# A change to a kernel

A Trainium2 kernel in Tile. Each change is traced through the code before it is run; then its result is given, and at the end why.

## The inputs

From the reference program:

~~~python
D_MODEL = 1024
BATCH = 1
SEQ = 1024
DEPTH = 1
DEC_BATCH = 8
DEC_SEQ = 1
PAST_LEN = 8192
PAGE_SIZE = 128
SB_HEADS = 8
SB_HEAD_DIM = 64
SB_WIDTH = SB_HEADS * SB_HEAD_DIM
SB_BLOCK = 128
SB_BIAS_INIT = -8.0
GLA_HEADS = 4
GLA_HEAD_K = 64
GLA_HEAD_V = 128
GLA_K_WIDTH = GLA_HEADS * GLA_HEAD_K
GLA_V_WIDTH = GLA_HEADS * GLA_HEAD_V
GLA_GATE_RANK = 16
GLA_TAU = 16.0
GLA_CHUNK = 64
D_FF = 4 * D_MODEL
ALPHA = (2.0 * DEPTH) ** 0.25
BETA = (8.0 * DEPTH) ** -0.25
LN_EPS = 1e-5
GN_EPS = 1e-6
IN_SPLITS = (SB_WIDTH, SB_WIDTH, SB_WIDTH, GLA_K_WIDTH, GLA_K_WIDTH, GLA_V_WIDTH, GLA_V_WIDTH,
             GLA_GATE_RANK, D_MODEL, D_MODEL)
N_IN = 3 * SB_WIDTH + 2 * GLA_K_WIDTH + 2 * GLA_V_WIDTH + GLA_GATE_RANK + 2 * D_MODEL
kernel_name = "stickbreak_gla_deepnorm_adaln_step"
_first_inputs = setup_inputs
_narrow_inputs = setup_inputs
~~~

## The kernel

This version passes the check below. Parts that the changes do not touch are left out, as marked.

~~~python
import heapq
from contextlib import ExitStack
import numpy as np
import concourse.bass as bass
import concourse.tile as tile
from concourse import mybir
from concourse._compat import with_exitstack
F32 = mybir.dt.float32
F32R = mybir.dt.float32r
I32 = mybir.dt.int32
U8 = mybir.dt.uint8
AF = mybir.ActivationFunctionType
ALU = mybir.AluOpType
AX = mybir.AxisListType
PSUM = bass.MemoryType.PSUM
P = 128
D = 1024
T = 1024
NB = 8
HS = 8
DFF = 4096
ALPHA = 2.0 ** 0.25
LN_EPS = 1e-5
GN_EPS = 1e-6
C_Q, C_K, C_V = 0, 512, 1024
C_GQ, C_GK, C_GV, C_GR, C_GL = 1536, 1792, 2048, 2560, 3072
C_BA, C_BB = 3088, 4112
ADA_LAG, SLAG = 16.0, 3.0
K_PACE, K_LAG, V_LAG = 8.5, 4.0, 9.0
A_LAG, A_PACE, B_LAG, SG_MAX = 8.0, 2.0, 3.0, 5
N_HK, N_MID, N_RAW, N_W, N_KV = 8, 10, 3, 3, 3
class Flow:
    def __init__(self):
        self.t, self.q, self.n = 0.0, [], 0
    def spawn(self, gen, lag=0.0):
        heapq.heappush(self.q, (self.t + lag, self.n, gen, None))
        self.n += 1
    def one(self):
        due, n, gen, cond = heapq.heappop(self.q)
        self.t = max(self.t, due)
        if cond is not None and not cond():
            heapq.heappush(self.q, (self.t + 0.5, n, gen, cond))
            return
        w = next(gen, "end")
        if w != "end":
            lag, cond = (0.0, w) if callable(w) else (w or 0.0, None)
            heapq.heappush(self.q, (self.t + lag, n, gen, cond))
    def due(self, budget=1.5):
        until = self.t + budget
        polled = 0
        while self.q and self.q[0][0] <= min(self.t, until) and polled < 40:
            polled += 1
            self.one()
    def run(self, streams):
        wait = [None] * len(streams)
        idle = 0
        def ready(x):
            w = wait[x]
            return w is None or (w() if callable(w) else self.t >= w)
        while streams:
            for x in range(len(streams)):
                if ready(x):
                    break
            else:
                times = [w for w in wait if w is not None and not callable(w)]
                if times and (not self.q or self.q[0][0] > min(times)):
                    self.t = max(self.t, min(times))
                    continue
                idle += 1
                assert self.q and idle < 100000, "nothing left that could go on"
                self.one()
                continue
# ... lines 73 to 78 left out
            if w == "end":
                del streams[x], wait[x]
            else:
                wait[x] = w if callable(w) else self.t + w
            self.due()
    def drain(self):
        while self.q:
            self.one()
@with_exitstack
def tile_trunk_step(ctx: ExitStack, tc: tile.TileContext, i: dict, o: dict):
    nc = tc.nc
    V, S, G, E = nc.vector, nc.scalar, nc.gpsimd, nc.tensor
    cp = ctx.enter_context(tc.tile_pool(name="cp", bufs=1))
    sb = ctx.enter_context(tc.tile_pool(name="sb", bufs=1))
    ps = ctx.enter_context(tc.tile_pool(name="ps", bufs=1, space=PSUM))
    def hk(shape, name, dt=F32):
        return sb.tile(list(shape), dt, tag="hk", name=name, bufs=N_HK)
    def mid(shape, name, dt=F32):
        return sb.tile(list(shape), dt, tag="mid", name=name, bufs=N_MID)
    def fa(shape, name, dt=F32):
        return sb.tile(list(shape), dt, tag="fa", name=name, bufs=8)
    def b1(name):
        return sb.tile([P, 512], F32R, tag="b1", name=name, bufs=16)
    def b2(name):
        return sb.tile([P, 512], F32R, tag="b2", name=name, bufs=16)
    def small(shape, name, dt=F32):
        return sb.tile(list(shape), dt, tag="small", name=name, bufs=5)
    def lns(shape, name):
        return sb.tile(list(shape), F32, tag="lns", name=name, bufs=10)
    def raw(shape, name):
        return sb.tile(list(shape), F32, tag="raw", name=name, bufs=N_RAW)
    def kvt(shape, name):
        return sb.tile(list(shape), F32, tag="kv", name=name, bufs=N_KV)
    def dk(shape, name):
        return sb.tile(list(shape), F32, tag="dk", name=name, bufs=4)
    def p_mm(shape=(P, 512), name="pmm"):
        return ps.tile(list(shape), F32, tag="mm", name=name, bufs=2)
    def p_z(shape=(P, 512), name="pz"):
        return ps.tile(list(shape), F32, tag="z", name=name, bufs=2)
    def p_big(x, shape=(P, 512), name="pbig"):
        return (p_mm, p_z)[x % 2](shape, name)
    def p_tr(shape=(P, 512), name="ptr"):
        return ps.tile(list(shape), F32, tag="tr", name=name, bufs=2)
    flow = Flow()
    def mm(out, lhsT, rhs, start, stop, **kw):
        n = 1
        for x in out.shape[1:]:
            n *= x
        passes, m = (1, 128) if lhsT.dtype == F32R else (4, max(32, out.shape[0]))
        flow.t += max(0.03, n * passes / 2400.0 * (m / 128.0 if m < 128 else 1.0))
        return E.matmul(out, lhsT, rhs, start=start, stop=stop, **kw)
    def turn(out, in_, idn):
        flow.t += 0.11
        E.transpose(out, in_, idn)
    x_p = i["x_prompt"][0]
    x_s = i["x_sample"].rearrange("b t d -> (b t) d")
    w_ada, w_in = i["w_ada"][0], i["w_in"][0]
    w_up = (i["w_up_a"][0], i["w_up_b"][0])
    w_o, w_ff1, w_ff2 = i["w_o"][0], i["w_ff1"][0], i["w_ff2"][0]
    ck = i["cache_k"].rearrange("l n (g r) h d -> (l n g) (r h d)", r=4)
    cv = i["cache_v"].rearrange("l n (g r) h d -> (l n g) (r h d)", r=4)
    st0 = i["state_gla"][0]
    y_p = o["y_prompt"][0]
    y_s = o["y_sample"].rearrange("b t d -> (b t) d")
    nk_p = o["new_k_prompt"][0, 0].rearrange("t h d -> t (h d)")
    nv_p = o["new_v_prompt"][0, 0].rearrange("t h d -> t (h d)")
    ns_p = o["new_state_prompt"][0, 0]
    nk_s = o["new_k_sample"][0].rearrange("b t h d -> (b t) (h d)")
# ... lines 147 to 156 left out
    ident = cp.tile([P, P], F32, name="ident")
    G.memset(ident, 0.0)
    G.affine_select(ident, ident, [[-1, P]], ALU.not_equal, 1.0, base=0, channel_multiplier=1)
    sel = cp.tile([P, 8], F32, name="sel")
# ... lines 161 to 164 left out
    for c in range(2):
        t = cp.tile([P, 8], F32, name=f"sel2_{c}")
        V.tensor_tensor(t, ident[:, 32 * c : 32 * c + 8], ident[:, 64 + 32 * c : 72 + 32 * c], ALU.add)
        sel2.append(t)
    ones = cp.tile([P, P], F32, name="ones")
    V.memset(ones, 1.0)
    eps_ln = cp.tile([P, 1], F32, name="eps_ln")
    V.memset(eps_ln, LN_EPS)
    eps_gn = cp.tile([P, 1], F32, name="eps_gn")
    V.memset(eps_gn, GN_EPS)
    zcol = cp.tile([P, 1], F32, name="zcol")
    V.memset(zcol, 0.0)
    tri = cp.tile([P, P], F32, name="tri")
    G.memset(tri, 1.0)
    G.affine_select(tri, tri, [[-1, P]], ALU.is_gt, 0.0, base=0, channel_multiplier=1)
    invm = cp.tile([P, P], F32, name="invm")
# ... lines 181 to 185 left out
    gmask = cp.tile([P, 4, P], U8, name="gmask")
# ... lines 187 to 194 left out
    hmask = cp.tile([P, 512], U8, name="hmask")
    V.tensor_copy(hmask, hm_f)
    nat = cp.tile([P, 512], F32, name="nat")
# ... lines 198 to 203 left out
    bias_b = cp.tile([P, HS], F32, name="bias_b")
    nc.scalar.dma_start(bias_b, i["sb_bias"][0].partition_broadcast(P))
    nbias_b = cp.tile([P, HS], F32, name="nbias_b")
    V.tensor_scalar(nbias_b, bias_b, -1.0, None, ALU.mult)
    bias_c = cp.tile([P, 2], F32, name="bias_c")
# ... lines 209 to 211 left out
    gnorm = cp.tile([P, 1], F32, name="gnorm")
    nc.scalar.dma_start(gnorm, i["gla_norm_g"].rearrange("o (p u) -> (o p) u", u=1))
    bgla = cp.tile([P, 2], F32, name="bgla")
    nc.scalar.dma_start(bgla, i["b_gla_g"].rearrange("o (c p) -> (o p) c", p=P))
    wg2 = cp.tile([P, 256], F32, name="wg2")
    for q in range(4):
        nc.scalar.dma_start(wg2[32 * q : 32 * q + 16], i["w_gla_g2"][0])
    idx = cp.tile([P, NB * 16], I32, name="idx")
# ... lines 220 to 224 left out
    pid = cp.tile([P, 1], I32, name="pid")
# ... lines 226 to 229 left out
    def ln_stats(xs, n):
        st = lns([P, 2, 6], "st")
        for h in range(2):
            V.bn_stats(st[:n, h, :], xs[h][:n])
        mv = lns([P, 2], "mv")
        V.bn_aggr(mv[:n], st[:n].rearrange("p a b -> p (a b)"))
        rs = lns([P, 1], "rs")
        S.activation(rs[:n], mv[:n, 1:2], AF.Sqrt, bias=eps_ln[:n])
        V.reciprocal(rs[:n], rs[:n])
        return mv[:n, 0:1], rs[:n]
    def normed(dst, xs, n):
        mu, rs = ln_stats(xs, n)
        for h in range(2):
            V.tensor_scalar(dst[h][:n], xs[h][:n], mu, rs, ALU.subtract, ALU.mult)
    def split(src, hi, lo, eng=None):
        S.activation(hi, src, AF.Copy)
        (eng or G).tensor_tensor(lo, src, hi.bitcast(F32), ALU.subtract)
    def load_split(src_ap, a, b, name):
        r = raw([P, a, b], name)
        nc.sync.dma_start(r, src_ap)
        h = sb.tile([P, a, b], F32R, tag="whi", name=name + "h", bufs=N_W)
        lo = sb.tile([P, a, b], F32R, tag="wlo", name=name + "l", bufs=N_W)
        split(r, h, lo)
        return r, h, lo
    def w_cols(w, c0, n):
        return w[:, c0 : c0 + n].rearrange("(k p) c -> p k c", p=P)
    cT = cp.tile([P, 8, 32], F32, name="cT")
    V.memset(cT, 0.0)
    c9 = raw([9, D], "c9")
    nc.sync.dma_start(c9[0:1], i["c_prompt"])
    nc.sync.dma_start(c9[1:9], i["c_sample"])
    S.activation(c9, c9, AF.Silu)
    pt = p_tr([P, 8, 16], "pcT")
    for k in range(8):
        turn(pt[:, k, 0:9], c9[:, P * k : P * k + P], ident[0:9, 0:9])
    V.tensor_copy(cT[:, :, 0:9], pt[:, :, 0:9])
    done = set()
    adaT = cp.tile([P, 3, 4, 4, 9], F32, name="adaT")
    VEC = {"sh1": (0, 0), "sc1": (0, 2), "gt1": (1, 0), "sh2": (1, 2), "sc2": (2, 0), "gt2": (2, 2)}
    def ada_col(vec, k):
        g, j0 = VEC[vec]
        return adaT[:, g, k % 4, j0 + k // 4, 0:1]
    def ada_smp(vec):
        g, j0 = VEC[vec]
        return adaT[:, g, :, j0 : j0 + 2, 1:9].rearrange("p c j r -> p j c r")
    ada_acc = cp.tile([P, 512], F32, name="ada_acc")
    def ada(g):
        for j in range(4):
            c0 = 2048 * g + 512 * j
            nc.scalar.dma_start(ada_acc[32 * j : 32 * j + 32], i["b_ada"][0, c0 : c0 + 512].partition_broadcast(32))
        pa = p_mm(name="pa") if g == 0 else None
        for k in range(8):
            r = kvt([P, 2048], "ra")
            nc.sync.dma_start(r, w_ada[P * k : P * k + P, 2048 * g : 2048 * g + 2048])
            if g:
                yield ADA_LAG
                pa = p_tr(name="pa")
            for j in range(4):
                mm(
                    pa[32 * j : 32 * j + 32], cT[:, k, :], r[:, 512 * j : 512 * j + 512],
                    start=g > 0 or k == 0, stop=g > 0 or k == 7,
                )
            if g or k == 7:
                V.tensor_tensor(ada_acc, ada_acc, pa, ALU.add)
            if g:
                yield ADA_LAG
        adn = ada_acc
        pt = p_tr([P, 4, P], "pada")
# ... lines 298 to 303 left out
        if g in (0, 2):
            j0 = 2 if g == 0 else 0
            V.tensor_scalar(adaT[:, g, :, j0 : j0 + 2, :], adaT[:, g, :, j0 : j0 + 2, :], 1.0, None, ALU.add)
        if g in (1, 2):
            j0 = 0 if g == 1 else 2
            for j in range(2):
                jj = j0 + j
# ... lines 311 to 315 left out
    hsT = cp.tile([P, 8, 32], F32, name="hsT")
    V.memset(hsT, 0.0)
    def transposed(xts, evac):
        for k in range(8):
            pt = p_tr([P, 4, P], "pT")
            for t in range(4):
                turn(pt[:, t, :], xts[t][k // 4][:, P * (k % 4) : P * (k % 4) + P], ident)
            evac(k, pt.rearrange("p a b -> p (a b)"))
    def sample_T(xs, scale, shift, dst):
        pt = p_tr([P, 8, 8], "psT")
        for k in range(8):
            turn(pt[:, k, :], xs[k // 4][0:8, P * (k % 4) : P * (k % 4) + P], ident[0:8, 0:8])
        t = small([P, 2, 4, 8], "tsT")
        V.tensor_tensor(t, pt.rearrange("p (j c) r -> p j c r", j=2), scale, ALU.mult)
        V.tensor_tensor(dst[:, :, 0:8].rearrange("p (j c) r -> p j c r", j=2), t, shift, ALU.add)
    xnT = []
    ada0 = ada(0)
    for n in range(2):
        xts = []
        for t in range(4):
# ... lines 336 to 338 left out
            xw = sb.tile([P, D], F32, tag=("whi", "wlo")[t % 2], name="xw", bufs=N_W)
# ... lines 340 to 344 left out
        def evac(k, p, xk=xk):
            S.activation(xk[k], p, AF.Copy)
# ... lines 347 to 354 left out
    for n in range(2):
        for k in range(8):
            t = xnT[n][k]
            V.tensor_scalar(t, t, ada_col("sc1", k), ada_col("sh1", k), ALU.mult, ALU.add)
            split(t, hhi[k][n], hlo[k][n], V if n == 0 or k % 2 else G)
    sT = cp.tile([P, 41, 8], F32, name="sT")
    def proj_T(w, c, n):
        p = p_mm()
        m = c.stop - c.start
        for k in range(8):
            mm(p[:m], w[0][:, k, c], hhi[k][n], start=k == 0, stop=False)
            mm(p[:m], w[1][:, k, c], hhi[k][n], start=False, stop=False)
            mm(p[:m], w[0][:, k, c], hlo[k][n], start=False, stop=k == 7)
            if k % 2 and k < 7:
                yield
        return p[:m]
    def smp(r, n, slot, nat=None):
# ... lines 372 to 378 left out
        def rest():
            if slot is not None:
                p2 = p_tr([P, 8], "ps2")
                mm(p2[:n, 0:8], part[:, :n], sel, start=True, stop=True)
                S.activation(sT[:n, slot, :], p2[:n, 0:8], AF.Copy)
                done.add(("sT", slot))
            if nat is not None:
                p3 = p_tr([8, P], "ps3")
                mm(p3[:, :n], sel, part[:, :n], start=True, stop=True)
                nat(p3[:, :n])
            yield 0.0
        flow.spawn(rest(), SLAG)
    def nat_proj(c0, out, scr, nat, slot=None):
        def sums(part, cc):
            p3 = p_tr([8, 256], "ps3n")
            mm(p3, sel, part, start=True, stop=True)
            V.tensor_copy(nat[:, 256 * cc : 256 * cc + 256], p3)
            if slot is not None:
                p2 = p_tr([P, 2, 8], "pgv")
                for c in range(2):
                    mm(p2[:, c, :], part[:, P * c : P * c + P], sel, start=True, stop=True)
                V.tensor_copy(sT[:, slot + 2 * cc : slot + 2 * cc + 2, :], p2)
            done.add(("nats", c0, cc))
            yield 0.0
        for cc in range(2):
            c1 = c0 + 256 * cc
            ws = []
            pn = p_tr([P, 256], "pns")
            for kk in range(2):
                r, h, lo = load_split(
                    w_in[512 * kk : 512 * kk + 512, c1 : c1 + 256].rearrange("(k p) c -> p k c", p=P), 4, 256, "wn"
                )
                for k in range(4):
                    mm(pn[32 * k : 32 * k + 32], hsT[:, 4 * kk + k, :], r[:, k, :], start=kk == 0, stop=kk == 1)
                ws.append((h, lo))
            part = hk([P, 256], "partn")
            S.activation(part, pn, AF.Copy)
            flow.spawn(sums(part, cc), SLAG)
            for t in range(8):
                n, c = t // 4, slice(P * (t % 4), P * (t % 4) + P)
                p = p_big(t, [P, 256])
                for k in range(8):
                    h, lo = ws[k // 4]
                    mm(p, hhi[k][n][:, c], h[:, k % 4, :], start=k == 0, stop=False)
                    mm(p, hhi[k][n][:, c], lo[:, k % 4, :], start=False, stop=False)
                    mm(p, hlo[k][n][:, c], h[:, k % 4, :], start=False, stop=k == 7)
                    if k == 3:
                        yield
                vt = hk([P, 256], "vnat")
                S.activation(vt, p, AF.Copy)
                if out is not None:
                    nc.scalar.dma_start(out[P * t : P * t + P, 256 * cc : 256 * cc + 256], vt)
                nc.scalar.dma_start(scr[n][cc][P * (t % 4) : P * (t % 4) + P, :], vt)
                yield
            done.add(("nat", c0, cc))
# ... lines 434 to 436 left out
        def to_q(p, c=c):
            S.activation(q_nat[:, P * c : P * c + P], p, AF.Copy)
            done.add(("q", c))
        smp(r, P, None, to_q)
    osT = cp.tile([P, 4, 32], F32, name="osT")
    V.memset(osT, 0.0)
    def gather(src, b, j, name):
        t = kvt([P, 2048], name)
        G.indirect_dma_start(t, None, src, bass.IndirectOffsetOnAxis(ap=idx[:, 16 * b + j : 16 * b + j + 1], axis=0))
        return t
    def k_task():
        yield lambda: all(("q", c) in done for c in range(4))
        for b in range(NB):
# ... lines 450 to 452 left out
            qb = ps.tile([P, 512], F32, tag="qb", name="qb", bufs=1)
# ... lines 454 to 459 left out
    def k_dot(j, z, qb, kt):
        k3 = kt.rearrange("p (r c) -> p r c", c=512)
        V.tensor_tensor(k3, k3, qb[:, None, :].to_broadcast([P, 4, 512]), ALU.mult)
        V.tensor_reduce(z[:, :, :, j], kt.rearrange("p (r h d) -> p r h d", r=4, h=8), AX.X, ALU.add)
        yield 0.0
    def k_post(b, z):
# ... lines 466 to 493 left out
        col = sb.tile([P, 1], F32, tag="col", name="ccol", bufs=2)
# ... lines 495 to 504 left out
    def v_task(b, wT):
        if b:
            yield lambda: ("v", b - 1) in done
        va = ps.tile([P, 512], F32, tag="va", name="va", bufs=1)
        V.memset(va, 0.0)
        left = [16]
        def product(j, vt):
            for r in range(4):
                mm(
                    va[32 * r : 32 * r + 8], wT[:, r, j, :], vt[:, 512 * r : 512 * r + 512],
                    start=j == 0, stop=j == 15,
                )
            left[0] -= 1
            yield 0.0
        for j in range(16):
            vt = gather(cv, b, j, "vt")
            flow.spawn(product(j, vt), V_LAG)
            yield K_PACE if b < NB - 1 else 0.6 * K_PACE
        yield lambda: left[0] == 0
        done.add(("v", b))
        vz = hk([P, 512], "vz")
        V.memset(vz, 0.0)
        V.copy_predicated(vz, hmask, va)
        yield 5.0
        po = p_tr([P, 4], "posT")
        for c in range(4):
            mm(po[:, c : c + 1], vz[:, P * c : P * c + P], ones[:, 0:1], start=True, stop=True)
        V.tensor_copy(osT[:, :, b], po)
        if b == NB - 1:
            done.add("decode")
    def attn_block(hp, h2, t, qT, kT):
        h = 2 * hp + h2
        rg = slice(64 * h2, 64 * h2 + 64)
        n = P * (t + 1)
        outs = {}
        later = None
        for s0 in range(512 * ((n - 1) // 512), -1, -512):
            w = min(512, n - s0)
            sg, kp = hk([P, 512], "sg"), hk([P, 512], "kp")
            pz = p_z()
            mm(pz[:, :w], qT[t // 4][rg, P * (t % 4) : P * (t % 4) + P], kT[s0 // 512][rg, :w], start=True, stop=True)
            S.activation(sg[:, :w], pz[:, :w], AF.Sigmoid, bias=bias_b[:, h : h + 1], scale=0.125)
            S.activation(kp[:, :w], pz[:, :w], AF.Sigmoid, bias=nbias_b[:, h : h + 1], scale=-0.125)
            if later is None:
                G.tensor_tensor(sg[:, w - P : w], sg[:, w - P : w], tri, ALU.mult)
                G.tensor_tensor(kp[:, w - P : w], kp[:, w - P : w], tri, ALU.mult)
                G.tensor_tensor(kp[:, w - P : w], kp[:, w - P : w], invm, ALU.add)
            init = 1.0 if later is None else later[:, 0:1]
            V.tensor_tensor_scan(
                kp[:, 0:w][:, ::-1], kp[:, 0:w][:, ::-1], zcol.to_broadcast([P, w]), init, ALU.mult, ALU.max
            )
            V.tensor_tensor(sg[:, 0 : w - 1], sg[:, 0 : w - 1], kp[:, 1:w], ALU.mult)
# ... lines 557 to 561 left out
    def attn_proj(hp):
# ... lines 563 to 567 left out
        for n in range(2):
            p = yield from proj_T(ws["q"][1:], slice(0, P), n)
            S.activation(qT[n], p, AF.Copy)
            yield
        def to_k(p):
            k_n = small([8, P], "k_n")
            S.activation(k_n, p, AF.Copy)
            nc.scalar.dma_start(nk_s[:, P * hp : P * hp + P], k_n)
        smp(ws["k"][0], P, None, to_k)
        for n in range(2):
            p = yield from proj_T(ws["k"][1:], slice(0, P), n)
            S.activation(kT[n], p, AF.Copy)
            yield
        def k_out():
            for n in range(2):
                pt = p_tr([P, 4, P], "pkn")
                for t in range(4):
                    turn(pt[:, t, :], kT[n][:, P * t : P * t + P], ident)
                kn = hk([P, 4, P], "kn")
                S.activation(kn, pt, AF.Copy)
                nc.scalar.dma_start(
                    nk_p[512 * n : 512 * n + 512, P * hp : P * hp + P].rearrange("(t p) c -> p t c", p=P), kn
                )
                yield 2.0
            done.add(("k_out", hp))
        flow.spawn(k_out(), 4.0)
        flow.spawn(attn_task(hp, qT, kT), 4.0)
    live = [0]
    def attn_task(hp, qT, kT):
        yield lambda: ("nat", C_V, hp // 2) in done
        vp = [mid([P, 4, P], f"vp{x}") for x in range(2)]
        for x in range(2):
            c0 = P * (hp % 2)
            nc.sync.dma_start(vp[x], d_v[x][hp // 2][:, c0 : c0 + P].rearrange("(t p) c -> p t c", p=P))
        for t in range(8):
            ob = small([P, P], "ob")
            for h2 in range(2):
                need = t // 4 + 1
                yield lambda: live[0] + need <= SG_MAX
                live[0] += need
                ats = attn_block(hp, h2, t, qT, kT)
                flow.spawn(attn_back(hp, t, h2, ats, vp, ob, need), A_LAG + 1.5 * need)
                yield A_PACE
    def attn_back(hp, t, h2, ats, vp, ob, need):
        for ent in ats.values():
            sg, _, w = ent
            pt = p_tr([P, 4, P], "paT")
            for b in range(w // P):
                turn(pt[:, b, :], sg[:, P * b : P * b + P], ident)
            at = fa([P, 4, P], "at")
            S.activation(at[:, : w // P], pt[:, : w // P], AF.Copy)
            ent[1] = at
            yield 0.4
        live[0] -= need
        yield B_LAG
        po = p_z([P, P], "po")
        rg = slice(64 * h2, 64 * h2 + 64)
        for s in range(t + 1):
            mm(
                po[rg, :], vp[s // 4][:, s % 4, rg], ats[512 * (s // 4)][1][:, s % 4, :], start=s == 0, stop=s == t,
            )
        S.activation(ob[rg], po[rg], AF.Copy)
        if ("half", hp, t) in done:
            nc.scalar.dma_start(d_o[0][hp][t // 4][:, P * (t % 4) : P * (t % 4) + P], ob)
            done.add(("attn", hp, t))
        done.add(("half", hp, t))
    def log_sig(dst, x, b, tmp):
        S.activation(tmp, x, AF.Abs, bias=b)
        S.activation(tmp, tmp, AF.Exp, scale=-1.0)
        S.activation(tmp, tmp, AF.Ln, bias=1.0)
        V.tensor_scalar(dst, x, b, 0.0, ALU.add, ALU.min)
        V.tensor_tensor(dst, dst, tmp, ALU.subtract)
    def rms_gate(o_ap, gate, dst, n):
        sq = hk([P, 512], "sq")
        S.activation(sq[:, :n], o_ap, AF.Square)
        yield 3.0
        pm = p_tr()
        mm(pm[:, :n], ones, sq[:, :n], start=True, stop=True)
        S.activation(sq[:, :n], pm[:, :n], AF.Sqrt, bias=eps_gn, scale=1.0 / P)
        V.reciprocal(sq[:, :n], sq[:, :n])
        V.tensor_tensor(sq[:, :n], sq[:, :n], o_ap, ALU.mult)
        V.scalar_tensor_tensor(dst, sq[:, :n], gnorm, gate, ALU.mult, ALU.mult)
    gmt = cp.tile([P, 4, P], F32, name="gmt")
    V.memset(gmt, 0.0)
    ogs = cp.tile([P, 4, 32], F32, name="ogs")
    V.memset(ogs, 0.0)
    SL_GQ, SL_GK, SL_GV, SL_GR, SL_GL, SL_BA, SL_BB = 12, 14, 16, 20, 24, 25, 33
    s_car = [cp.tile([P, P], F32, name=f"s_car{hp}") for hp in range(2)]
    glT = cp.tile([P, 256], F32, name="glT")
    def gla():
        rl = small([P, 8, 16], "wgl")
        nc.sync.dma_start(rl, w_cols(w_in, C_GL, 16))
        hl = small([P, 8, 16], "wglh", F32R)
        ll = small([P, 8, 16], "wgll", F32R)
        split(rl, hl, ll)
        smp(rl, 16, SL_GL)
        for n in range(2):
            p = yield from proj_T((hl, ll), slice(0, 16), n)
            for x in range(2):
                q = 2 * n + x
                S.activation(glT[32 * q : 32 * q + 16], p[:, 256 * x : 256 * x + 256], AF.Copy)
            yield
        for hp in range(2):
            V.memset(s_car[hp], 0.0)
        before = None
        for n in range(2):
            for hp in range(2):
                if before is not None:
                    yield lambda before=before: ("core",) + before in done
                before = (hp, n)
                dcy = []
                flow.spawn(gla_decay(hp, n, dcy), 3.0)
                srs = []
                for h2 in range(2):
                    wr = load_split(w_cols(w_in, C_GR + P * (2 * hp + h2), P), 8, P, "wgr")
                    if n == 0:
                        smp(wr[0], P, SL_GR + 2 * hp + h2)
                    p = yield from proj_T(wr[1:], slice(0, P), n)
                    sr = mid([P, 512], f"sr{n}")
                    S.activation(sr, p, AF.Sigmoid)
                    V.tensor_tensor(sr, sr, p, ALU.mult)
                    srs.append(sr)
                    yield
                wq = load_split(w_cols(w_in, C_GQ + P * hp, P), 8, P, "wgq")
                if n == 0:
                    smp(wq[0], P, SL_GQ + hp)
                yield lambda: len(dcy) > 0
                ki, ke, eb = dcy
                qd = fa([P, 512], "qd")
                p = yield from proj_T(wq[1:], slice(0, P), n)
                V.scalar_tensor_tensor(qd, p, 0.125, eb, ALU.mult, ALU.mult)
                yield
                wk = load_split(w_cols(w_in, C_GK + P * hp, P), 8, P, "wgk")
                if n == 0:
                    smp(wk[0], P, SL_GK + hp)
                p = yield from proj_T(wk[1:], slice(0, P), n)
                V.tensor_tensor(ki, ki, p, ALU.mult)
                V.tensor_tensor(ke, ke, p, ALU.mult)
                flow.spawn(gla_core(hp, n, qd, ki, ke, eb, srs), 4.0)
    def gla_decay(hp, n, dcy):
        b, tmp = hk([P, 512], "b"), hk([P, 512], "gtmp")
        for x in range(2):
            cs = slice(256 * x, 256 * x + 256)
            q = slice(32 * (2 * n + x), 32 * (2 * n + x) + 16)
            p = p_tr([P, 256])
            mm(p, wg2[q, P * hp : P * hp + P], glT[q], start=True, stop=True)
            log_sig(tmp[:, cs], p, bgla[:, hp : hp + 1], b[:, cs])
        for c in range(8):
            cs = slice(64 * c, 64 * c + 64)
            V.tensor_tensor_scan(b[:, cs], ones[:, 0:64], tmp[:, cs], 0.0, ALU.mult, ALU.add)
        ki, ke, eb = (fa([P, 512], x) for x in ("ki", "ke", "eb"))
        S.activation(eb, b, AF.Exp, scale=1.0 / 16)
        S.activation(ki, b, AF.Exp, scale=-1.0 / 16)
        b3 = b.rearrange("p (c x) -> p c x", x=64)
        V.tensor_tensor(
            ke.rearrange("p (c x) -> p c x", x=64), b3[:, :, 63:64].to_broadcast([P, 8, 64]), b3, ALU.subtract
        )
        S.activation(ke, ke, AF.Exp, scale=1.0 / 16)
        dcy += [ki, ke, eb]
        yield 0.0
    def gla_core(hp, n, qd, ki, ke, eb, srs):
        ken = hk([P, 4, P], "ken")
        pt = p_tr([P, 4, P], "pke")
        for t in range(4):
            turn(pt[:, t, :], ke[:, P * t : P * t + P], ident)
        S.activation(ken, pt, AF.Copy)
        gv = [mid([P, 2, 256], f"gv{x}") for x in range(2)]
        for x in range(2):
            nc.sync.dma_start(gv[x], d_gv[n][hp][256 * x : 256 * x + 256, :].rearrange("(t p) c -> p t c", p=P))
        sa = [hk([P, 4, P], f"sa{x}") for x in range(2)]
        V.tensor_copy(sa[0][:, 0, :], s_car[hp])
        yield 4.0
        for half in range(2):
            pu = p_tr([P, 4, P], "pu")
            for cc in range(4):
                c = 4 * half + cc
                t, r = c // 2, 64 * (c % 2)
                for h2 in range(2):
                    mm(
                        pu[64 * h2 : 64 * h2 + 64, cc, :], ken[r : r + 64, t, 64 * h2 : 64 * h2 + 64],
                        gv[t // 2][r : r + 64, t % 2, P * h2 : P * h2 + P], start=True, stop=True,
                    )
                nxt = sa[(c + 1) // 4][:, (c + 1) % 4, :] if c < 7 else s_car[hp]
                V.scalar_tensor_tensor(
                    nxt, sa[c // 4][:, c % 4, :], eb[:, 64 * c + 63 : 64 * c + 64], pu[:, cc, :], ALU.mult, ALU.add
                )
            yield 2.0
        if n == 1:
            nc.scalar.dma_start(ns_p[2 * hp : 2 * hp + 2].rearrange("h k v -> (h k) v"), s_car[hp])
        yield 2.0
        for h2 in range(2):
            rg = slice(64 * h2, 64 * h2 + 64)
            pa = p_tr([P, 4, P], "patt")
            for t in range(4):
                c = slice(P * t, P * t + P)
                mm(pa[:, t, :], ki[rg, c], qd[rg, c], start=True, stop=True)
            V.copy_predicated(gmt, gmask, pa)
            yield 4.0
            po = p_z([P, 512], "pgo")
            for t in range(4):
                oc = po[:, P * t : P * t + P]
                mm(
                    oc, gv[t // 2][:, t % 2, P * h2 : P * h2 + P], gmt[:, t, :], start=t == 0, stop=False,
                    skip_group_check=True,
                )
                for x in range(2):
                    ci = 2 * t + x
                    mm(
                        oc[:, 64 * x : 64 * x + 64], sa[ci // 4][rg, ci % 4, :], qd[rg, 64 * ci : 64 * ci + 64],
                        start=False, stop=t == 3 and x == 1, skip_group_check=True,
                    )
            flow.spawn(gla_out(hp, n, h2, po, srs[h2]), 3.0)
            yield 3.0
    def gla_out(hp, n, h2, po, sr):
        og = hk([P, 512], "og")
        yield from rms_gate(po, sr, og, 512)
        nc.scalar.dma_start(d_o[1][2 * hp + h2][n], og)
        if h2:
            done.add(("core", hp, n))
    def gla_sample():
        yield lambda: all(("sT", x) in done for x in range(SL_GQ, SL_BA) if not SL_GV <= x < SL_GV + 4)
        yield lambda: all(("nats", C_GV, x) in done for x in range(2))
        qT, kT2 = sT[:, SL_GQ : SL_GQ + 2, :], sT[:, SL_GK : SL_GK + 2, :]
        s0t = kvt([P, 2, 2, 4, P], "s0")
        s0 = [[s0t[:, hp, x] for x in range(2)] for hp in range(2)]
        for hp in range(2):
            for x in range(2):
                nc.sync.dma_start(
                    s0[hp][x], st0[4 * x : 4 * x + 4, 2 * hp : 2 * hp + 2].rearrange("b h k v -> (h k) b v")
                )
        gs = hk([P, 512], "gs")
        la, tm, dec_, inv, qd = (gs[:, 16 * x : 16 * x + 16].rearrange("p (a b) -> p a b", b=8) for x in range(5))
        qm, am = (
            gs[:, 96 + 32 * x : 128 + 32 * x].rearrange("p (a b c) -> p a b c", a=2, b=8) for x in range(2)
# ... lines 802 to 805 left out
        for hp in range(2):
            p = p_tr([P, 8], "plas")
            mm(p, wg2[0:16, P * hp : P * hp + P], sT[0:16, SL_GL, :], start=True, stop=True)
            log_sig(la[:, hp], p, bgla[:, hp : hp + 1], tm[:, hp])
        yield 6.0
        S.activation(dec_, la, AF.Exp, scale=1.0 / 16)
        S.activation(inv, la, AF.Exp, scale=-1.0 / 16)
        V.scalar_tensor_tensor(qd, qT, 0.125, dec_, ALU.mult, ALU.mult)
        V.tensor_tensor(inv, inv, kT2, ALU.mult)
        V.tensor_tensor(inv, inv, qd, ALU.mult)
        for dst, src in ((qm, qd), (am, inv)):
            V.memset(dst, 0.0)
            for h2 in range(2):
                rg = slice(64 * h2, 64 * h2 + 64)
                V.tensor_copy(dst[rg, :, :, h2], src[rg])
        yield 5.0
        pa = p_tr([P, 32], "patts")
        mm(pa, ones, am.rearrange("p a b c -> p (a b c)"), start=True, stop=True)
        pi = p_z([P, 32], "pinter")
        for hp in range(2):
            for b in range(8):
                mm(pi[:, 16 * hp + 2 * b : 16 * hp + 2 * b + 2], s0[hp][b // 4][:, b % 4, :], qm[:, hp, b, :], start=True, stop=True)
        gvT = sT[:, SL_GV : SL_GV + 4, :].rearrange("p (a c) b -> p a c b", a=2)
        V.tensor_tensor(ot, pa.rearrange("p (a b c) -> p a c b", a=2, b=8), gvT, ALU.mult)
# ... lines 830 to 838 left out
        for hp in range(2):
            for b in range(8):
                pv = p_tr([P, P], "pvb")
                for h2 in range(2):
                    h = 2 * hp + h2
                    mm(
                        pv[64 * h2 : 64 * h2 + 64], ident[32:40, 32 + b : 33 + b].to_broadcast([8, 64]),
                        gv_nat[:, P * h : P * h + P], start=True, stop=True,
                    )
                V.tensor_scalar(s0[hp][b // 4][:, b % 4, :], s0[hp][b // 4][:, b % 4, :], dec_[:, hp, b : b + 1], None, ALU.mult)
                V.scalar_tensor_tensor(
                    s0[hp][b // 4][:, b % 4, :], pv, kT2[:, hp, b : b + 1], s0[hp][b // 4][:, b % 4, :], ALU.mult, ALU.add
                )
                yield 1.5
            for x in range(2):
                nc.scalar.dma_start(
                    ns_s[4 * x : 4 * x + 4, 2 * hp : 2 * hp + 2].rearrange("b h k v -> (h k) b v"), s0[hp][x]
                )
            yield 3.0
    def branch_gates():
        blocks = [(x, m) for x in range(2) for m in range(8)]
        while blocks:
            some = blocks[: 3 if len(blocks) == 3 else 1]
            del blocks[: len(some)]
            ws = []
            for n in range(2):
                for y, (x, m) in enumerate(some):
                    if n == 0:
                        ws.append(load_split(w_cols(w_in, (C_BA, C_BB)[x] + P * m, P), 8, P, "wbr"))
                        smp(ws[y][0], P, (SL_BA, SL_BB)[x] + m)
                    p = yield from proj_T(ws[y][1:], slice(0, P), n)
                    g = hk([P, 512], "brg")
                    S.activation(g, p, AF.Sigmoid)
                    nc.scalar.dma_start(d_br[x][m][n], g)
                    yield 0.0
                if not blocks:
                    done.add(("gates", n))
    def sample_gates():
        yield lambda: all(("sT", SL_BA + m) in done for m in range(16))
        S.activation(sT[:, SL_BA : SL_BA + 16, :], sT[:, SL_BA : SL_BA + 16, :], AF.Sigmoid)
        done.add("gates_s")
    def rows(vec, alloc=hk):
        out = []
        for h in range(2):
            t = alloc([P, 512], "row")
            nc.sync.dma_start(t, vec[512 * h : 512 * h + 512].partition_broadcast(P))
            out.append(t)
        return out
    def sub_ln(xs, n, g_t, b_t):
        normed(xs, xs, n)
        for h in range(2):
            G.tensor_tensor(xs[h][:n], xs[h][:n], g_t[h][:n], ALU.mult)
            G.tensor_tensor(xs[h][:n], xs[h][:n], b_t[h][:n], ALU.add)
    def halves(dram, n, name, alloc=hk):
        out = []
        for h in range(2):
            t = alloc([n, 512], name)
            nc.sync.dma_start(t, dram[:, 512 * h : 512 * h + 512])
            out.append(t)
        return out
    def sample_rows(*drams):
        t = kvt([8, 4, 512], "srow")
        for x, dram in enumerate(drams):
            nc.sync.dma_start(t[:, 2 * x : 2 * x + 2, :], dram.rearrange("b (h c) -> b h c", h=2))
        return [[t[:, 2 * x + h, :] for h in range(2)] for x in range(2)]
    def store(dram, xs, n):
        for h in range(2):
            nc.scalar.dma_start(dram[:, 512 * h : 512 * h + 512], xs[h][:n])
    ms, h2s = hsT, cT
    def mix_up(n, mh):
        yield lambda: all(("attn", hp, 4 * n + t) in done for hp in range(4) for t in range(4))
        yield lambda: ("core", 0, n) in done and ("core", 1, n) in done and ("gates", n) in done
        ohl = []
        for x in range(2):
            for k in range(4):
                r = hk([P, 512], "or")
                nc.sync.dma_start(r, d_o[x][k][n])
                h, lo = b1("oh"), b1("ol")
# ... lines 917 to 919 left out
        for m in range(8):
            acc = []
            r = raw([P, 2, 4, P], "ru")
            wh = sb.tile([P, 2, 4, P], F32R, tag="whi", name="wuh", bufs=N_W)
            wl = sb.tile([P, 2, 4, P], F32R, tag="wlo", name="wul", bufs=N_W)
# ... lines 925 to 945 left out
    def wo_tiles(cc):
        ws = []
        for kk in range(2):
            ws.append(load_split(
                w_o[512 * kk : 512 * kk + 512, 256 * cc : 256 * cc + 256].rearrange("(k p) c -> p k c", p=P),
                4, 256, "wo",
            ))
        return ws
    def mix_out(n, mh):
        yield lambda: "ada1" in done and "ada2" in done and ("core", 1, 1) in done
        yield lambda: all(("attn", hp, 7) in done for hp in range(4))
        yield 3.0
        gt_t, g_t, b_t = rows(d_gate[0][0], fa), rows(i["ln1_g"][0], fa), rows(i["ln1_b"][0], fa)
        xr = [halves(x_p[512 * n + P * t : 512 * n + P * t + P], P, "xr", mid) for t in range(4)]
        for cc in range(4):
            cs = slice(256 * (cc % 2), 256 * (cc % 2) + 256)
            hf = cc // 2
            ws = wo_tiles(cc)
            for t in range(4):
                c = slice(P * t, P * t + P)
                p = p_big(t, [P, 256])
                for k in range(8):
# ... lines 968 to 982 left out
    def mix_sample():
        V.memset(h2s, 0.0)
        got = []
        def up_sum(x, m0, part):
            p2 = p_tr([P, 2, 8], "pups2")
            for c in range(2):
                mm(p2[:, c, :], part[:, P * c : P * c + P], sel, start=True, stop=True)
            sl = (SL_BA, SL_BB)[x] + m0
            V.tensor_tensor(sT[:, sl : sl + 2, :], sT[:, sl : sl + 2, :], p2, ALU.mult)
            got.append(0)
            yield 0.0
        for x in (1, 0):
            if x == 0:
                yield lambda: "decode" in done
            for m0 in range(0, 8, 2):
                r = raw([P, 4, 256], "rus")
# ... lines 999 to 1002 left out
                for k in range(4):
                    mm(pp[32 * k : 32 * k + 32], src[:, k, :], r[:, k, :], start=True, stop=True)
                part = hk([P, 256], "partu")
                S.activation(part, pp, AF.Copy)
                flow.spawn(up_sum(x, m0, part), SLAG)
        yield lambda: len(got) == 8
        V.tensor_tensor(ms[:, :, 0:8], sT[:, SL_BA : SL_BA + 8, :], sT[:, SL_BB : SL_BB + 8, :], ALU.add)
        xs, gts = sample_rows(x_s, d_gate[0][1:9])
        def out_sum(cc, part):
            cs = slice(256 * (cc % 2), 256 * (cc % 2) + 256)
            hf = cc // 2
            p3 = p_tr([8, 256], "pos2")
            mm(p3, sel, part, start=True, stop=True)
            V.tensor_tensor(gts[hf][:, cs], gts[hf][:, cs], p3, ALU.mult)
            V.scalar_tensor_tensor(xs[hf][:, cs], xs[hf][:, cs], ALPHA, gts[hf][:, cs], ALU.mult, ALU.add)
            got.append(0)
            yield 0.0
        for cc in range(4):
# ... lines 1021 to 1065 left out
    def ffn(n, h2, smpl):
        NU = DFF // P
        f = [[fa([P, 512], f"f{t}{h}") for h in range(2)] for t in range(4)]
        yield lambda: ("h2", n) in done and (not smpl or "h2s" in done)
        yield 4.0
        pfs = ps.tile([P, 512], F32, tag="va", name="pfs", bufs=1) if smpl else None
        hid = {}
        def up_smp(u, part):
            p2 = p_tr([P, 8], "pfs2")
            mm(p2, part, sel, start=True, stop=True)
            hs = sb.tile([P, 40], F32, tag="hs", name="hs", bufs=6)
            V.memset(hs, 0.0)
            V.tensor_scalar(hs[:, 32:40], p2, 0.0, None, ALU.max)
            V.tensor_tensor(hs[:, 0:8], hs[:, 32:40], p2, ALU.mult)
            hid[u][2] = hs
            yield 0.0
        def up(u):
            r, wh, wl = load_split(w_cols(w_ff1, P * u, P), 8, P, "wf")
            hid[u] = [None, None, None]
            if smpl:
# ... lines 1086 to 1091 left out
                S.activation(part, pp, AF.Copy)
                flow.spawn(up_smp(u, part), SLAG)
            p = p_mm()
            for k in range(8):
# ... lines 1096 to 1098 left out
                mm(p, wh[:, k, :], lo, start=False, stop=k == 7)
                if k % 2 and k < 7:
                    yield
            rl = hk([P, 512], "rl")
# ... lines 1103 to 1107 left out
        def load_down(us):
            ws = []
            wide = []
            for x, u in enumerate(us):
# ... lines 1112 to 1114 left out
                else:
                    if not wide:
                        for nm in ("wwh", "wwl"):
                            wide.append(sb.tile([P, 2, 2, 512], F32R, tag="kv", name=nm, bufs=N_KV))
# ... lines 1119 to 1122 left out
                if smpl:
                    yield lambda: hid[u][2] is not None
                    for cc in range(2):
                        q = 32 * (2 * (u % 2) + cc)
                        mm(pfs[q : q + 32], hid[u][2][:, 0:32], r[:, cc, :], start=u < 2, stop=u >= NU - 2)
            return ws
        def down_tile(us, ws, t, cc):
            tk = slice(P * t, P * t + P)
            p = (p_z, p_tr)[cc]()
            for x, u in enumerate(us):
                h, lo, _ = hid[u]
                wh, wl = ws[x]
                mm(p, h[:, tk], wh[:, cc, :], start=x == 0, stop=False)
                mm(p, h[:, tk], wl[:, cc, :], start=False, stop=False)
                mm(p, lo[:, tk], wh[:, cc, :], start=False, stop=x == len(us) - 1)
            return p
        groups = [list(range(u, u + 2)) for u in range(0, NU, 2)]
# ... lines 1140 to 1143 left out
        for x, us in enumerate(groups[:-1]):
# ... lines 1145 to 1147 left out
            for t in range(4):
                for cc in range(2):
                    p = down_tile(us, ws, t, cc)
                    if x == 0:
                        V.tensor_copy(f[t][cc], p)
                    else:
                        V.tensor_tensor(f[t][cc], f[t][cc], p, ALU.add)
                    yield
# ... lines 1156 to 1165 left out
        if smpl:
# ... lines 1167 to 1170 left out
            for cc in range(2):
                p3 = p_tr([8, 512], "pfs3")
                mm(p3, sel2[cc], part, start=True, stop=True)
                V.tensor_tensor(gts[cc], gts[cc], p3, ALU.mult)
                V.scalar_tensor_tensor(xs[cc], xs[cc], ALPHA, gts[cc], ALU.mult, ALU.add)
# ... lines 1176 to 1195 left out
    h2a, h2b = [], []
    def main():
        yield from nat_proj(C_V, nv_p, d_v, v_nat)
        for hp in range(4):
            if hp:
                yield lambda: ("attn", hp - 1, 7) in done and ("k_out", hp - 1) in done
            yield from attn_proj(hp)
        mha, mhb = [], []
        yield from mix_up(0, mha)
        yield from mix_out(0, mha)
        yield from mix_up(1, mhb)
        flow.spawn(second_in(0, h2a, b1))
        yield from mix_out(1, mhb)
        flow.spawn(second_in(1, h2b, b2), 60.0)
        yield from ffn(0, h2a, False)
        yield from ffn(1, h2b, True)
    def second():
        yield from nat_proj(C_GV, None, d_gv, gv_nat, SL_GV)
        yield from gla()
    def v_smp():
        yield lambda: all(("nats", C_V, cc) in done for cc in range(2))
        nc.scalar.dma_start(nv_s, v_nat)
    def conditioning():
        for g in (1, 2):
            yield from ada(g)
    def samples():
        yield from gla_sample()
        yield lambda: ("core", 1, 1) in done and "gates_s" in done
        yield from mix_sample()
    flow.spawn(k_task())
    flow.spawn(conditioning(), 20.0)
    flow.spawn(sample_gates(), 50.0)
    flow.spawn(samples(), 100.0)
    flow.spawn(v_smp(), 20.0)
    flow.run([main(), second(), branch_gates()])
    flow.drain()
    print("flow", flow.t)
_INS = [
    "x_prompt", "x_sample", "cache_k", "cache_v", "state_gla", "page_table", "c_prompt", "c_sample",
# ... lines 1235 to 1237 left out
_OUTS = [
# ... lines 1239 to 1247 left out
def _build(arrays):
    import concourse.bacc as _bacc
    nc = _bacc.Bacc("TRN2", target_bir_lowering=False, num_devices=1)
    ins = {
        n: nc.dram_tensor(f"in_{n}", a.shape, mybir.dt.from_np(a.dtype), kind="ExternalInput").ap()
        for n, a in arrays.items()
    }
    outs = {n: nc.dram_tensor(f"out_{n}", s, F32, kind="ExternalOutput").ap() for n, s in _OUTS}
    with tile.TileContext(nc) as tc:
        with tc.manual_schedule(engines={mybir.EngineType.PE}):
            tile_trunk_step(tc, ins, outs)
    return nc
def kernel(**inputs):
    from concourse.bass_utils import run_bass_kernel_spmd as _run
    arrays = {n: np.ascontiguousarray(inputs[n]) for n in _INS}
    nc = _build(arrays)
    r = _run(nc, [{f"in_{n}": a for n, a in arrays.items()}], core_ids=[0])
    return tuple(r.results[0][f"out_{n}"] for n, _ in _OUTS)
~~~

## The check

Each version is built for the chip and then run in the instruction-level simulator with its race detector on. The run must end, and the outputs must be finite and agree with the reference within bounds. A version can fail by a data race, a semaphore race, a deadlock, NaN or inf, wrong values, a read of memory that it has not written, or a refusal by the build. The simulator fills memory that was never written with NaN and refuses most reads of bytes that still belong to an earlier tile. Tile gives a tile its slot at its first write; tiles of one tag take their slots in the order in which the code first writes them, while other ready work may be reordered; a deadlock over slots is found when the kernel is built.

## Change 1, to the kernel above

~~~diff
--- before.py
+++ after.py
@@ -25,10 +25,11 @@
 C_Q, C_K, C_V = 0, 512, 1024
 C_GQ, C_GK, C_GV, C_GR, C_GL = 1536, 1792, 2048, 2560, 3072
 C_BA, C_BB = 3088, 4112
-ADA_LAG, SLAG = 16.0, 3.0
+ADA_LAG, SLAG, G_LAG = 16.0, 3.0, 6.0
 K_PACE, K_LAG, V_LAG = 8.5, 4.0, 9.0
 A_LAG, A_PACE, B_LAG, SG_MAX = 8.0, 2.0, 3.0, 5
-N_HK, N_MID, N_RAW, N_W, N_KV = 8, 10, 3, 3, 3
+N_HK, N_MID, N_RAW, N_W, N_KV = 10, 8, 3, 3, 3
+GATES_EARLY = 5
 class Flow:
     def __init__(self):
         self.t, self.q, self.n = 0.0, [], 0
@@ -655,6 +656,7 @@
     s_car = [cp.tile([P, P], F32, name=f"s_car{hp}") for hp in range(2)]
     glT = cp.tile([P, 256], F32, name="glT")
     def gla():
+        done.add("gla")
         rl = small([P, 8, 16], "wgl")
         nc.sync.dma_start(rl, w_cols(w_in, C_GL, 16))
         hl = small([P, 8, 16], "wglh", F32R)
@@ -703,7 +705,7 @@
                 p = yield from proj_T(wk[1:], slice(0, P), n)
                 V.tensor_tensor(ki, ki, p, ALU.mult)
                 V.tensor_tensor(ke, ke, p, ALU.mult)
-                flow.spawn(gla_core(hp, n, qd, ki, ke, eb, srs), 4.0)
+                flow.spawn(gla_core(hp, n, qd, ki, ke, eb, srs), G_LAG)
     def gla_decay(hp, n, dcy):
         b, tmp = hk([P, 512], "b"), hk([P, 512], "gtmp")
         for x in range(2):
@@ -736,7 +738,7 @@
             nc.sync.dma_start(gv[x], d_gv[n][hp][256 * x : 256 * x + 256, :].rearrange("(t p) c -> p t c", p=P))
         sa = [hk([P, 4, P], f"sa{x}") for x in range(2)]
         V.tensor_copy(sa[0][:, 0, :], s_car[hp])
-        yield 4.0
+        yield G_LAG
         for half in range(2):
             pu = p_tr([P, 4, P], "pu")
             for cc in range(4):
@@ -747,14 +749,15 @@
                         pu[64 * h2 : 64 * h2 + 64, cc, :], ken[r : r + 64, t, 64 * h2 : 64 * h2 + 64],
                         gv[t // 2][r : r + 64, t % 2, P * h2 : P * h2 + P], start=True, stop=True,
                     )
+            for cc in range(4):
+                c = 4 * half + cc
                 nxt = sa[(c + 1) // 4][:, (c + 1) % 4, :] if c < 7 else s_car[hp]
                 V.scalar_tensor_tensor(
                     nxt, sa[c // 4][:, c % 4, :], eb[:, 64 * c + 63 : 64 * c + 64], pu[:, cc, :], ALU.mult, ALU.add
                 )
-            yield 2.0
+            yield G_LAG
         if n == 1:
             nc.scalar.dma_start(ns_p[2 * hp : 2 * hp + 2].rearrange("h k v -> (h k) v"), s_car[hp])
-        yield 2.0
         for h2 in range(2):
             rg = slice(64 * h2, 64 * h2 + 64)
             pa = p_tr([P, 4, P], "patt")
@@ -762,7 +765,7 @@
                 c = slice(P * t, P * t + P)
                 mm(pa[:, t, :], ki[rg, c], qd[rg, c], start=True, stop=True)
             V.copy_predicated(gmt, gmask, pa)
-            yield 4.0
+            yield G_LAG
             po = p_z([P, 512], "pgo")
             for t in range(4):
                 oc = po[:, P * t : P * t + P]
@@ -776,7 +779,7 @@
                         oc[:, 64 * x : 64 * x + 64], sa[ci // 4][rg, ci % 4, :], qd[rg, 64 * ci : 64 * ci + 64],
                         start=False, stop=t == 3 and x == 1, skip_group_check=True,
                     )
-            flow.spawn(gla_out(hp, n, h2, po, srs[h2]), 3.0)
+            flow.spawn(gla_out(hp, n, h2, po, srs[h2]), 2.0)
             yield 3.0
     def gla_out(hp, n, h2, po, sr):
         og = hk([P, 512], "og")
@@ -858,6 +861,7 @@
     def branch_gates():
         blocks = [(x, m) for x in range(2) for m in range(8)]
         while blocks:
+            yield lambda: len(blocks) > 16 - GATES_EARLY or "gla" in done
             some = blocks[: 3 if len(blocks) == 3 else 1]
             del blocks[: len(some)]
             ws = []
@@ -1211,6 +1215,7 @@
         yield from ffn(1, h2b, True)
     def second():
         yield from nat_proj(C_GV, None, d_gv, gv_nat, SL_GV)
+        yield lambda: ("attn", 3, 7) in done and ("k_out", 3) in done
         yield from gla()
     def v_smp():
         yield lambda: all(("nats", C_V, cc) in done for cc in range(2))
~~~

### Trace

1. Hunks in order.
- Constants: adds `G_LAG = 6.0` and `GATES_EARLY = 5`; tag `hk` goes from 8 to 10 slots, tag `mid` from 10 to 8.
- `gla`: marks `"gla"` in `done` at entry; `gla_core` is spawned at lag 6 instead of 4.
- `gla_core`: yields become `G_LAG`, one `yield 2.0` goes; the `scalar_tensor_tensor` reads of `pu` (tag `tr`) move after all eight matmuls of a half.
- `gla_out` is spawned at lag 2 instead of 3 (`po`, tag `z`; `og` and `sq`, tag `hk`).
- `branch_gates` pauses after 5 blocks until `"gla"`.
- `second` holds `gla` until `("attn", 3, 7)` and `("k_out", 3)`.

2. Space. Both tags have [P, 512] fp32 as their largest printed tile, 2 KiB per partition. Plus two and minus two slots nets to zero.

3. Peak of `mid` against 8. `mix_out` takes `xr`: 4 × `halves` = 8 tiles, all live through the `cc` loop. It first waits on `("core", 1, 1)` and all `("attn", hp, 7)`. By then every `vp` has been read by `attn_back`; `gv` is last read by the `po` matmuls; `srs[1]` is read in `rms_gate` before `done.add(("core", hp, n))`. Eight fit exactly. `xr` of `mix_out(1)` waits on the release of the `n = 0` set, which comes earlier in `main`. Whether `second_in` takes `mid` is in lines left out. In `gla`: `before` waits for the previous core, so 2 `sr` + 2 `gv` = 4, with no `vp` alive any more. During attention 2 `vp`, besides `qT` and `kT` with 2 each. The smaller pool matches the new order.

4. Do the generator conditions cycle? Attention needs `("nat", C_V, ...)` from `main` only. `gla` needs attention. Gates: `len(blocks)` is 16, 15, 14, 13, 12 on the passing trips; at 11, `11 > 11` is false and the stream waits for `"gla"`, set at the first line of `gla`. The lambda reads the live list, as intended. `mix_up(0)` needs `("core", 0, 0)`, `("core", 1, 0)`, `("gates", 0)`, all downstream of attention and not of `mix_up`. The last group still triggers at `len(blocks) == 3`. `gla_sample` needs `sT` slots 12 to 24, written through `smp` in `gla` at `n == 0`. Outside the decode stream's own marks, `k_task` needs only `("q", c)`. No cycle.

5. The `idle < 100000` assert. Pollers in the queue advance `t` by 0.5 each; `idle` counts `one()` calls while every stream is blocked. With a flow length of some thousands of units and about five pollers, the count is in the tens of thousands at worst, and only part of the time is fully blocked. `self.q` stays non-empty because `sample_gates` and `samples` are polling. Lines 73 to 78 of `run` are left out.

6. The moved `pu` reads. `pu` is [P, 4, 128] fp32, 2 KiB, one bank. Each matmul has `start=True, stop=True` on its own columns and quadrants. The Trainium skill, "PSUM — Partial Sum Buffer", states that a first matmul clears bits over the bank but not data, so columns `cc = 0..2` keep their values when `cc = 3` is written. The vector chain keeps its order: c = 0 writes `sa[0][:,1]`, c = 3 writes `sa[1][:,0]`, c = 7 writes `s_car[hp]`. Values are unchanged.

7. Row tiles in `pu`. `r = 64 * (c % 2)`: cc = 0 uses `ken[0:64]`, `gv[..][0:64]`; cc = 1 uses partitions 64 to 128. These are different row tiles of the array. Outputs: cc = 0, h2 = 0 writes `pu[0:64, 0, :]`; h2 = 1 writes `pu[64:128, 0, :]`; cc = 1, h2 = 0 writes `pu[0:64, 1, :]`; h2 = 1 writes `pu[64:128, 1, :]`. So row tile 0 and row tile 64 write the same bank in the same quadrants. The same skill page states that different row tiles may not access one bank at once, that software must synchronise them, and that two such writes raise the collision error.

8. What ordered them before? The removed interleave: after cc = 0's two matmuls came `V.scalar_tensor_tensor(..., pu[:, cc, :], ...)`. Tile serialises two engines on the same bank within a tensor, so the vector read waited on cc = 0's matmuls and cc = 1's matmuls waited on the vector read. That semaphore chain separated every switch of row tile: 0→64, 64→0, 0→64. After the change the eight matmuls are consecutive on TensorE with no instruction of another engine on `pu` between them. Tile gives two TensorE instructions queue order only, which does not cover different row tiles. Does another wait close it? cc = 1 reads `ken[64:128, 0]` and `gv[0]`, the same tiles that cc = 0 already waited on, so it gains no new wait. The Trainium skill, "TensorE: Matmul & The Clock Gate", states that matmuls in distinct row groups start about 4 ns apart and run concurrently; program order of start and end does not stop overlap. The first occurrence is `gla_core(0, 0)`, half 0, cc = 0 against cc = 1, with 128 fp32 columns each.

9. A test against the passing code: in `po`, `gv[...]` (128 rows) is followed by `sa[..][rg]` (64 rows) into one bank with no wait between. That is a full-array matmul beside a 64-row tile whose rows overlap its own; disjoint row tiles of one tiling mode do not meet there, since `rg` is fixed per `po`. `pa` also has fixed `rg`. In `attn_back` all matmuls use 128 rows. `gla_decay` takes a new `p_tr` tile per `x`. `pu` is the only printed tile with alternating row tiles, and only the interleave protected it.

10. Remaining places. `gmt` is written for h2 = 1 after the h2 = 0 `po` matmuls in program order, and Tile tracks that. `po` (tag `z`, 2 slots): h2 = 1 comes 3 + 6 units after the spawn of `gla_out` at lag 2 with an inner `yield 3.0`; two slots suffice, though `mix_out(0)` and `pinter` share the tag and `mix_up`'s PSUM use is left out. `fa` has 8 slots: `qd, ki, ke, eb` per core, with no `at` alive now. `hk` gains slots while `ken`, `sa` live longer; a slot deadlock with `mix_up` and gates running alongside cannot be excluded from the printed lines, but no cycle is visible. The dropped `yield 2.0` carried no dependency.

11. Weighing. Space, conditions and values hold. A build-time slot deadlock from the new schedule is possible but not shown. The loss of ordering between row tiles 0 and 64 writing one `pu` bank is structural and present on every schedule, since the engine-crossing wait that separated them is gone. The forecast is a PSUM bank conflict in `gla_core`, with the residual chance that the detector treats TensorE queue order as sufficient here.

Verdict before the run: it fails with a data race (chance of passing: 22 in 100).

### Result

The version failed with a data race.

~~~text
PsumBankConflict: PSUM bank conflict (core 0): PE WRITE(pu_6267) and the earlier PE WRITE(pu_6267) both use PSUM bank 0, partitions 0-31, and nothing orders them: the earlier instruction is PE instruction #2953 and engine PE is only synchronized with PE instructions through #2920. PSUM collision: two Tensor Engine matmuls from different row tiles (stationary operands at SBUF partitions 0 and 64, tiling mode 64x64) write the same PSUM bank quadrant (partitions 0-63 and 0-63) without ordering. The PE array runs different row tiles of one tiling mode concurrently; on trn2 this is NRT error 1004 (PSUM_COLLISION) at 4 or more fp32 columns per matmul and silently wrong sums at 1-2 columns.
Prior Instruction I-6268 :  PE Matmult wait:S[DVE_49]>=561 out=[dt.float32@pu_6267_set:[[512, 64], [1, 128]]] in=[dt.float32@gv0_6195_set:[[512, 64], [1, 128]], dt.float32@ken_6188_set:[[512, 64], [1, 64]]] start_tensor_calc=True stop_tensor_calc=True tile_size=(64, 64) tile_position=(0, 0) 
Current Instruction I-6270 :  PE Matmult out=[dt.float32@pu_6267_set+128:[[512, 64], [1, 128]]] in=[dt.float32@gv0_6195_set+32768:[[512, 64], [1, 128]], dt.float32@ken_6188_set+32768:[[512, 64], [1, 64]]] start_tensor_calc=True stop_tensor_calc=True tile_size=(64, 64) tile_position=(64, 0) 
~~~

## Trying a fix

Steps 7 and 8 found this fault: `pu_6267` is the `pu` they name, I-6268 is `cc = 0` at SBUF partition 0 and I-6270 is `cc = 1` at 64. Giving each row tile its own bank keeps the change's eight consecutive matmuls.

~~~diff
--- before.py
+++ after.py
@@ -741,5 +741,5 @@
         yield G_LAG
         for half in range(2):
-            pu = p_tr([P, 4, P], "pu")
+            pu = [p_tr([P, 2, P], f"pu{x}") for x in range(2)]
             for cc in range(4):
                 c = 4 * half + cc
@@ -747,5 +747,5 @@
                 for h2 in range(2):
                     mm(
-                        pu[64 * h2 : 64 * h2 + 64, cc, :], ken[r : r + 64, t, 64 * h2 : 64 * h2 + 64],
+                        pu[cc % 2][64 * h2 : 64 * h2 + 64, cc // 2, :], ken[r : r + 64, t, 64 * h2 : 64 * h2 + 64],
                         gv[t // 2][r : r + 64, t % 2, P * h2 : P * h2 + P], start=True, stop=True,
                     )
@@ -754,5 +754,5 @@
                 nxt = sa[(c + 1) // 4][:, (c + 1) % 4, :] if c < 7 else s_car[hp]
                 V.scalar_tensor_tensor(
-                    nxt, sa[c // 4][:, c % 4, :], eb[:, 64 * c + 63 : 64 * c + 64], pu[:, cc, :], ALU.mult, ALU.add
+                    nxt, sa[c // 4][:, c % 4, :], eb[:, 64 * c + 63 : 64 * c + 64], pu[cc % 2][:, cc // 2, :], ALU.mult, ALU.add
                 )
             yield G_LAG
~~~

Even `cc` now writes one bank from row tile 0 and odd `cc` another from row tile 64, so no bank meets both. The next half's tiles wait for the vector reads. Both `tr` slots are briefly held at once, but each printed user of `tr` evacuates its tile before yielding, so a slot deadlock is unlikely. PSUM space is unchanged. A second fault hidden behind the first, in left-out lines, is the main risk. Chance of passing: 86 in 100.

The patched version passed the check.

The patched version passed. The message's two row tiles now write separate banks, so the patch cures the fault and keeps eight consecutive matmuls per half. Its price is that a half needs both `tr` slots at once. The forecast said that each printed user of `tr` evacuates its tile before yielding; for `pada` that rests on left-out lines, since its reads are not printed. No other printed tile needs the mend. The patched version was not run on a chip.

## Why change 1 failed

The deciding rule comes from the Trainium skill, "PSUM — Partial Sum Buffer": different row tiles may not access one bank at the same time, and software must synchronise them.

Before the change, `V.scalar_tensor_tensor(..., pu[:, cc, :], ...)` between trips likely forced a semaphore chain through VectorE, which parted the row tiles. At 128 columns per matmul a chip would be harmed too, with error 1004 (not run).

The trace in hindsight. Steps 7 and 8 decided it, and step 8's first pair is the pair reported. Step 4 is wrong in a side detail: `gla_sample` waits on `sT` slots 12 to 24 without 16 to 19, which `sums` in `nat_proj` writes, and slot 24 comes from `smp(rl, 16, SL_GL)` ahead of the loop over `n`.

Step 5 rested on a guessed flow length and left-out lines of `run`, step 3 on the left-out `second_in`, step 10 on the left-out `mix_up`. The patched version keeps the change's pools, lags and conditions and passed, which settles the doubts over slots and `idle` for this schedule and shows no second fault. The residual chance in step 11 fell away: the detector did not accept TensorE queue order between row tiles. Step 9's `po` case passes in the simulator, which settles nothing about the chip.

To carry over. When reads of a PSUM tile are moved out from between its matmuls, list each matmul's operand start partition: matmuls from different row tiles of one tiling mode that write the same quadrant of one bank need a wait or an explicit drain between them, or separate PSUM tiles.
